# A change to a kernel

A Trainium2 kernel in raw Bass. Each change is traced through the code before it is run; then its result is given, and at the end why.

## The inputs

From the reference program:

~~~python
D_MODEL = 1024
BATCH = 1
SEQ = 1024
DEPTH = 1
GRID_W = 64
CTX_LEN = 256
HEAD_DIM = 64
ATTN_WIDTH = D_MODEL // 2
N_Q_HEADS = ATTN_WIDTH // HEAD_DIM
N_KV_HEADS = N_Q_HEADS // 4
Q_PER_KV = N_Q_HEADS // N_KV_HEADS
KV_WIDTH = N_KV_HEADS * HEAD_DIM
WINDOW = 128
BLOCK = 128
ROPE_BASE = 10000.0
RWKV_WIDTH = D_MODEL // 2
RWKV_HEAD_DIM = 64
RWKV_HEADS = RWKV_WIDTH // RWKV_HEAD_DIM
DECAY_LORA = 32
ICLR_LORA = 32
GATE_LORA = 96
RWKV_IN_WIDTH = 3 * RWKV_WIDTH + DECAY_LORA + ICLR_LORA + GATE_LORA
SHORT_CONV = 3
N_BRANCHES = 2
IN_WIDTH = ATTN_WIDTH + 2 * KV_WIDTH + RWKV_IN_WIDTH + N_BRANCHES * D_MODEL
D_FF = 4 * D_MODEL
N_MOD = 6
NORM_EPS = 1e-6
LNX_EPS = 1e-5 * RWKV_HEAD_DIM
IN_SPLITS = [ATTN_WIDTH, ATTN_WIDTH + KV_WIDTH, ATTN_WIDTH + 2 * KV_WIDTH,
             ATTN_WIDTH + 2 * KV_WIDTH + RWKV_IN_WIDTH]
DEPTH_2 = 2
MEM_LEN = 256
N_MIX_HEADS = D_MODEL // HEAD_DIM
N_MEM_HEADS = 4
N_TOK_HEADS = N_MIX_HEADS - N_MEM_HEADS
Q_LORA = 384
def setup_inputs(seed=0):
    out = dict(first_inputs(seed))
    for name, value in second_inputs(seed + 1).items():
        if name != "x":
            out[name + "_2"] = value
    return out
def setup_inputs(seed=0):
    import zlib
    import numpy as np
    out = dict(_drawn_inputs(seed))
    spreads = {}
    factors = {'ctx': 4.648,
     'norm1_g': 3.715,
     'sink': 8.0,
     'decay_w0': 3.457,
     'decay_w2': 3.744,
     'k_k': 8.0,
     'k_a': 3.039,
     'lnx_w': 8.0,
     'lnx_b': 8.0,
     'mem_2': 3.66,
     'mla_q_norm_2': 8.0,
     'mla_w_uq_2': 3.113,
     'mla_kv_norm_2': 8.0,
     'lru_conv_b_2': 6.287,
     'lru_b_rgate_2': 64.0,
     'lru_b_igate_2': 64.0,
     'w_mem_kv_2': 3.545,
     'ln_g_2': 4.005,
     'ln_b_2': 3.443}
    for name, (base, spread) in spreads.items():
        noise = np.random.default_rng([zlib.crc32(name.encode()), seed]).standard_normal(out[name].shape)
        drawn = base * np.exp(spread * noise) if base else spread * noise
        out[name] = jnp.asarray(drawn.astype(out[name].dtype))
    for name, factor in factors.items():
        out[name] = (out[name] * factor).astype(out[name].dtype)
    return out
~~~

## The kernel

This version passes the check below. Parts that the changes do not touch are left out, as marked.

~~~python
from contextlib import ExitStack, contextmanager
import numpy as np
import concourse.bass as bass
from concourse import mybir
F32 = mybir.dt.float32
I32 = mybir.dt.int32
F32R = mybir.dt.float32r
ALU = mybir.AluOpType
ACT = mybir.ActivationFunctionType
AX_X = mybir.AxisListType.X
P = 128
D = 1024
KD = D // P
T = 1024
CT = 256
# ... lines 16 to 20 left out
PAIRS = RW // P
DL, IL, GL = 32, 32, 96
GRID_W = 64
# ... lines 24 to 27 left out
QL, KVL, QKN, QKR = 384, 256, 64, 32
QKD = QKN + QKR
TH, MH = 12, 4
TW = TH * HD
# ... lines 32 to 38 left out
BK = 32
SLOT = 8192
# ... lines 41 to 46 left out
AT_RAW = AT_Y + KD * ALL
# ... lines 48 to 55 left out
def rows(ap, t, width=P):
    return ap[bass.ds(t * width, width), :]
# ... lines 58 to 69 left out
        at, w = CONST[name]
# ... lines 71 to 87 left out
    half = QKR // 2
# ... lines 89 to 93 left out
    row = np.repeat(np.arange(T // GRID_W, dtype=np.float32), GRID_W)
# ... lines 95 to 104 left out
    before = (i[:, None] < i[None, :]).astype(np.int32)
# ... lines 106 to 127 left out
class Core:
    def __init__(self, nc, ctx, ins, out):
        self.nc, self.ins, self.out = nc, ins, out
# ... lines 131 to 136 left out
        self.gain = ctx.enter_context(nc.sbuf_tensor("gain", [P, 3, KD], F32))
        self.small = ctx.enter_context(nc.sbuf_tensor("small", [P, 64], F32))
        self.psum = ctx.enter_context(nc.psum_tensor("psum", [P, 8, 512], F32))
        self.stages, self.held = 0, None
        self.stored, self.stores = ctx.enter_context(nc.semaphore("stored")), 0
# ... lines 142 to 173 left out
        at, self.stores = self.stores, self.stores + 16 * n
        return self.stored, at
    def sp_storing(self, n):
        at, self.sp_stores = self.sp_stores, self.sp_stores + 16 * n
        return self.sp_stored, at
    def sem(self, name):
        self.sems += 1
        self.used.append(self.held.enter_context(self.nc.semaphore(f"{name}_{self.sems}")))
        return self.used[-1]
    def pair(self, name):
        return [self.sem(f"{name}{j}") for j in range(2)]
    def mat(self, name, parts=P):
        at, w = CONST[name]
        return self.mats[0:parts, at:at + w]
    def slot(self, first, *shape, at=0, parts=P):
        return self.view(F32, first, shape, at, parts)
# ... lines 190 to 192 left out
        n, at = int(np.prod(shape)), int(first * SLOT) + at
        if (at, n, dtype) not in self.places:
# ... lines 195 to 205 left out
        at = PARAM_ROWS[name] + j
# ... lines 207 to 210 left out
    nc, ins = C.nc, C.ins
    raw = C.slot(0, PARAM_TILES, P, at=AT_RAW + T * KD + D)
    loaded, cleared, turned, C.params_ready = (C.sem(n) for n in ("loaded", "cleared", "turned", "params_ready"))
# ... lines 214 to 265 left out
def alternate(order, *programs):
    for which in order:
        next(programs[which])
def start_rows(C, yT):
    nc, ins = C.nc, C.ins
    NT = ALL // P
    raw_x, raw_c = C.slot(0, T // P, D, at=AT_RAW), C.slot(0, CT // P, D, at=AT_STAGE)
    junk = C.slot(0, 1, D, at=AT_RAW + T // P * D)[:, 0, :]
    ssq, rstd = C.cols[:, 0:NT], C.cols[:, 16:16 + NT]
    squared, rooted, dstep, turned, copied = (C.sem(n) for n in ("squared", "rooted", "dstep", "turned", "copied"))
    x_ready = [C.sem(f"x_ready{t}") for t in range(NT)]
    C.turned = turned
    def raw(t):
        return raw_c[:, t, :] if t < CT // P else raw_x[:, t - CT // P, :]
    first = FirstModulation(C)
# ... lines 281 to 347 left out
    def __init__(self, C):
        self.C = C
        self.w = C.slot(0, KD, self.COLS * self.WC)
        self.flat = C.slot(0, 1, self.WC, at=KD * self.COLS * self.WC)[:, 0, :]
        self.open, self.silu, self.cleared, self.product, self.flat_ready, self.turned, self.added = (
            C.sem(n) for n in ("m_open", "m_silu", "m_cleared", "m_product", "m_flat", "m_turned", "m_added"))
        self.w_ready = [C.sem(f"m_w{k}") for k in range(KD)]
        self.gate = C.cols[:, 32:48].rearrange("p (v k) -> p v k", v=2)
        self.cond = C.params[:, PARAM_ROWS["c_rows"]:PARAM_ROWS["c_rows"] + 2 * KD].rearrange("p (v k) -> p v k", v=2)
        C.gained = C.sem("gained")
    def clear(self, pool):
        self.C.nc.gpsimd.memset(self.flat, 0.0).then_inc(self.cleared, 1)
    def load(self, sp):
        for k in range(KD):
            sp.dma_start(self.w[:, k, :], self.C.ins["w_ada"][0, k * P:(k + 1) * P, 0:self.COLS * self.WC])\
                .then_inc(self.w_ready[k], 16)
# ... lines 364 to 391 left out
        C, nc = self.C, self.C.nc
# ... lines 393 to 410 left out
    C.h_ready = C.sem("h_ready")
    shifted = C.slot(0, 4, 512, at=AT_RAW)
# ... lines 413 to 432 left out
def weight_tile(w, kt, hi, lo, pieces, store, width=P, by_token=False, halves=1):
# ... lines 434 to 437 left out
        self.C, self.tiles, self.one_bank = C, tiles, one_bank
# ... lines 439 to 441 left out
        self.done, self.evac, self.w_split, self.stage_free, self.stored, self.padded = (
            C.sem(n) for n in ("done", "evac", "w_split", "stage_free", "l_stored", "padded"))
# ... lines 444 to 448 left out
        self.slots = len(self.steps) + 2
# ... lines 450 to 454 left out
        tiles, G, sent = self.tiles, len(self.tiles), [0]
        def load(g):
            if g >= 2:
                sp.wait_ge(self.w_split, 2 * (g - 1))
            for dst, src in tiles[g]["src"](self.raw[:, g % 2, 0:tiles[g]["kt"], :]):
                sp.dma_start(dst, src).then_inc(self.w_ready[g % 2], 16)
        def store(g):
            if g >= 1:
                sp.wait_ge(self.stored, sent[0])
                sp.sem_inc(self.stage_free, 1)
            sp.wait_ge(self.evac, self.until[g])
            for dst, src in tiles[g]["store"](self.stage[:, g % 2, :]):
                sp.dma_start(dst, src).then_inc(self.stored, 16)
                sent[0] += 16
# ... lines 469 to 483 left out
        nc, tiles = self.C.nc, self.tiles
# ... lines 485 to 505 left out
        C, last = self.C, {}
# ... lines 507 to 540 left out
        nc, C = self.C.nc, self.C
# ... lines 542 to 563 left out
class Prepare:
# ... lines 565 to 578 left out
        self.C, self.rw, self.chunked, self.v_chunked = C, rw, chunked, v_chunked
        self.bonus, self.gate_in, self.blocks = bonus, gate_in, blocks
# ... lines 581 to 587 left out
        first = place[0]
# ... lines 589 to 600 left out
        self.slots = self.LEAD + self.PER * (self.ITEMS - 1) + self.DEPTH
        self.at = {"dve": {}, "act": {}, "pe": {}}
# ... lines 603 to 615 left out
        self.loaded = {x: C.sem(f"loaded_{x}") for x in ("hw", "hg", "r", "k", "v")}
        self.outs = C.pair("outs")
        self.diag_out, self.diag_done, self.finished = (C.sem(n) for n in ("diag_out", "diag_done", "finished"))
# ... lines 619 to 627 left out
        C, ins, H = self.C, self.C.ins, self.HALF
        at, dv = self.at, self.at["dve"]
# ... lines 630 to 640 left out
        def load(n, x):
            if n >= 1:
                sp.wait_ge(self.dstep, self.last_conv(n - 1, x))
            r0 = "rkv".index(x) * RW + n // 2 * P
            w = H + 4 if n % 2 == 0 else H + 2
            sp.dma_start(self.raw[x][:, 0:w], self.rw[r0:r0 + P, (n % 2) * (H + 2):(n % 2) * (H + 2) + w])\
                .then_inc(self.loaded[x], 16)
# ... lines 648 to 693 left out
        C, nc = self.C, self.C.nc
        dv, ac, pv = self.at["dve"], self.at["act"], self.at["pe"]
        tt, ts, stt = nc.vector.tensor_tensor, nc.vector.tensor_scalar, nc.vector.scalar_tensor_tensor
        count = [0]
# ... lines 698 to 795 left out
    def pair(self, bank):
        return self.C.psum[:, bank:bank + 2, :].rearrange("p a b -> p (a b)")[:, 0:self.HALF]
    def scalar(self, act):
        C, nc = self.C, self.C.nc
# ... lines 800 to 858 left out
    def tensor(self, pe):
        C, H = self.C, self.HALF
# ... lines 861 to 919 left out
    def __init__(self, C, prep, blocks, inv, inv_t):
        self.C, self.prep = C, prep
        self.blocks = blocks.rearrange("n r c -> n (r c)")
        self.inv, self.inv_t = (a.rearrange("n r c -> n (r c)") for a in (inv, inv_t))
        n = BK * BK
        self.N, self.Y, self.tmp = (C.solve[:, x:x + w] for x, w in ((0, n), (n, n), (2 * n, n // 4)))
        self.Yt = self.N
        self.fetched, self.sstep, self.sent = (C.sem(x) for x in ("fetched", "sstep", "sent"))
        self.OPS = 2 * (BK - 1) + 3
        self.slots = self.BATCH * self.SLOTS + 1
# ... lines 930 to 943 left out
        for dst, src in ((self.inv, self.Y), (self.inv_t, self.Yt)):
# ... lines 945 to 951 left out
        count = [0]
# ... lines 953 to 984 left out
        self.C, self.prep, self.lin, self.lin_free = C, prep, lin, lin_free
# ... lines 986 to 1004 left out
        self.end = place[0]
        self.UNITS = (T // P) * (NQ // 2)
        self.slots = self.LEAD + 2 * self.UNITS + 5
# ... lines 1008 to 1030 left out
        C, ins = self.C, self.C.ins
# ... lines 1032 to 1064 left out
        C = self.C
# ... lines 1066 to 1146 left out
        C, nc = self.C, self.C.nc
# ... lines 1148 to 1188 left out
        C, nc = self.C, self.C.nc
        tt, ts, stt = nc.vector.tensor_tensor, nc.vector.tensor_scalar, nc.vector.scalar_tensor_tensor
# ... lines 1191 to 1262 left out
def front(C, tiles, one_bank, rw, chunked, v_chunked, bonus, gate_in, blocks, inv, inv_t, window):
# ... lines 1264 to 1268 left out
    LIN, PREP, WIN, SOLVE = range(4)
    first_single = lin.first_slot(one_bank)
    START = 15
    order = []
# ... lines 1273 to 1335 left out
class Attend:
    DEPTH = PV = 2
    def __init__(self, C, pairs, y_hi, y_lo, at):
        self.C, self.pairs, self.y_hi, self.y_lo = C, pairs, y_hi, y_lo
# ... lines 1340 to 1346 left out
        self.end = place[0]
# ... lines 1348 to 1350 left out
        C = self.C
        self.G = 2 * len(self.units)
        self.slots = self.G + 3
        self.first = [0]
# ... lines 1355 to 1362 left out
        self.loaded, self.sent = C.pair(f"{mark}_loaded"), [0, 0]
# ... lines 1364 to 1386 left out
        cols = slice(512 * (b // 4), 512 * (b // 4) + 512)
# ... lines 1388 to 1394 left out
    def sync(self, sp):
        last = T // P
        for p, m in enumerate(self.pairs):
            j = p % 2
            if p >= 2:
                sp.wait_ge(self.pv, last * (p - 1))
                sp.wait_ge(self.evac, last * (p - 1))
            for dst, src in m["load"](self.q[:, j], self.k[:, j], self.v[:, j], self.gate[:, j, :]):
                sp.dma_start(dst, src).then_inc(self.loaded[j], 16)
                self.sent[j] += 16
            m["loaded"] = self.sent[j]
    def tensor(self, pe):
        C = self.C
# ... lines 1408 to 1459 left out
    def vector(self, dve):
        nc, C = self.C.nc, self.C
# ... lines 1462 to 1488 left out
        done = 0
        def low(u):
            nonlocal done
            for p, cols, y in self.finished(u):
                row = self.pairs[p]["row"]
# ... lines 1494 to 1511 left out
    def scalar(self, act):
        nc, C = self.C.nc, self.C
        def expo(g):
# ... lines 1515 to 1519 left out
            ps = self.score_at(g % 2)
# ... lines 1521 to 1547 left out
def mixer(C, q96, kn, krope, v2, gate, qm, km, vm, y_hi, y_lo):
    def latent(p):
        def load(q, k, v, g):
            moves = [(q[0:QKD, e, :], q96[(2 * p + e) * QKD:(2 * p + e + 1) * QKD, :]) for e in range(2)]
            for e in range(2):
                h = 2 * p + e
                moves += [(k[0:QKN, e, :], kn[h * QKN:(h + 1) * QKN, :]), (k[QKN:QKD, e, :], krope)]
            return moves + [(v, v2[:, p * P:(p + 1) * P].rearrange("(a p) n -> p a n", p=P)),
                            (g, gate[p * P:(p + 1) * P, :])]
        return dict(row=p, load=load, causal=True, scale=float(QKD) ** -0.5, q=lambda q, e: q[0:QKD, e, :],
                    k=lambda k, e: k[0:QKD, e, :])
    def memory(p):
        def load(q, k, v, g):
            r = slice(p * P, (p + 1) * P)
            return [(q[:, 0, :], qm[r, :]), (k[:, 0, 0:256], km[r, :]),
                    (v[:, 0:2, :], vm[:, r].rearrange("(a p) n -> p a n", p=P)),
                    (g, gate[TW + p * P:TW + (p + 1) * P, :])]
        return dict(row=TW // P + p, load=load, causal=False, keys=256, scale=float(HD) ** -0.5,
                    q=lambda q, e: q[64 * e:64 * e + 64, 0, :], k=lambda k, e: k[64 * e:64 * e + 64, 0, 0:256])
# ... lines 1567 to 1569 left out
NCH = ALL // CH
CC = CT // CH
def recurrence(C, chunked, v_chunked, inv, inv_t, ysum, xT):
    nc, ins = C.nc, C.ins
    NU = 2 * 2 * PAIRS
    at = [0]
# ... lines 1576 to 1591 left out
    at[0] = 4 * SLOT + PAIRS * T
# ... lines 1593 to 1616 left out
    order = [(s, c) for s in range(NCH) for c in [(s, CC - 1 - s if s < CC else NCH + CC - 1 - s)]]
# ... lines 1618 to 1627 left out
    def half(e):
        return slice(64 * e, 64 * e + 64)
    def state(s, d, e):
        return SI[:, 2 * (s % 2) + d, e, :].rearrange("p (q v) -> p q v", v=HD)
    with C.block() as block:
        @block.gpsimd
        def _(pool):
# ... lines 1635 to 1638 left out
            def load(m):
                a = (2 * KD + m) * P
                pool.dma_start(ada[:, m % 2], ins["w_ada"][0, :, a:a + P].rearrange("(k p) n -> p k n", p=P))\
                    .then_inc(ada_ready[m % 2], 16)
# ... lines 1643 to 1851 left out
        def _(act):
# ... lines 1853 to 1863 left out
            for s, cs in order:
                for k, (x, d) in enumerate(TURNS):
                    n = ag_of(s, k)
                    act.wait_ge(ag, n + 1)
                    ps = C.psum[:, 2 + n % 2, :]
# ... lines 1869 to 1998 left out
class Chain:
    AHEAD = 4
    def __init__(self, C, tiles, at, stage, hidden):
        self.C, self.tiles, self.stage, self.hidden = C, tiles, stage, hidden
# ... lines 2003 to 2008 left out
        self.w_ready, self.evac = (C.pair(n) for n in ("w_ready", "evac"))
        self.totalled = C.sem("totalled")
        self.stored, self.sent = [C.sem(f"c_stored{j}") for j in range(len(stage))], [0] * len(stage)
        self.e_ready = [C.sem(f"e_ready{j}") for j in range(self.AHEAD)]
        self.count = {}
# ... lines 2014 to 2024 left out
        self.slots = len(tiles) + 1
    def gate_tiles(self):
        return [n for n, t in enumerate(self.tiles) if t["kind"] in ("gate", "gate_add")]
    def sync(self, sp):
        tiles = self.tiles
        def load(n):
            if "cut" in tiles[n]:
                return
            if n >= 2:
                sp.wait_ge(self.w_split, 2 * (n - 1))
            for dst, src in tiles[n]["src"](self.raw[:, n % 2, 0:tiles[n]["kt"], :]):
                sp.dma_start(dst, src).then_inc(self.w_ready[n % 2], 16)
        def store(n):
            t = tiles[n]
            if t["kind"] in ("store", "silu"):
                sp.wait_ge(self.evac[n % 2], n // 2 + 1)
                for dst, r in t["dst"]:
                    sp.dma_start(dst, self.stage[t["buf"]][r, :]).then_inc(self.stored[t["buf"]], 16)
        load(0)
        load(1)
        for n in range(len(tiles)):
            if n >= 1:
                if n + 1 < len(tiles):
                    load(n + 1)
                store(n - 1)
            yield
        store(len(tiles) - 1)
        for j, total in enumerate(self.sent):
            if total:
                sp.wait_ge(self.stored[j], total)
        yield
    def gpsimd(self, pool):
        nc, tiles = self.C.nc, self.tiles
        parts = [0, 0]
# ... lines 2059 to 2061 left out
            if "cut" in tiles[n]:
                raw, width, (sem, at) = tiles[n]["cut"]
# ... lines 2064 to 2066 left out
                parts[j] += 16 * tiles[n].get("parts", 1)
# ... lines 2068 to 2080 left out
    def tensor(self, pe):
        C = self.C
        for n, t in enumerate(self.tiles):
# ... lines 2084 to 2087 left out
            ps = C.psum[:, j, :]
# ... lines 2089 to 2098 left out
    def scalar(self, act):
        nc, C, tiles = self.C.nc, self.C, self.tiles
# ... lines 2101 to 2111 left out
        for n, t in enumerate(tiles):
            j, kind = n % 2, t["kind"]
            ps = C.psum[:, j, :]
# ... lines 2115 to 2157 left out
    def vector(self, dve):
        nc, C = self.C.nc, self.C
        tt, stt = nc.vector.tensor_tensor, nc.vector.scalar_tensor_tensor
        for n, t in enumerate(self.tiles):
            j, kind = n % 2, t["kind"]
            ps = C.psum[:, j, :]
# ... lines 2164 to 2209 left out
class Norms:
    def __init__(self, C, chain, norms, bank):
        self.C, self.chain, self.norms, self.bank = C, chain, norms, bank
        self.n_sum, self.n_root, self.n_rec, self.n_scaled, self.n_hi, self.n_ready = (
            C.sem(n) for n in ("n_sum", "n_root", "n_rec", "n_scaled", "n_hi", "n_ready"))
        adds = first = 0
        for m in norms:
            adds, m["first"] = adds + m["kt"] - 1, first
            m["adds"], first = adds, first + m["kt"]
    def per(self, m):
        return 1 + -(-m["kt"] // 2)
    def tensor(self, pe):
        C = self.C
        for i, m in enumerate(self.norms):
            pe.wait_ge(self.chain.acc_done, m["adds"])
            pe.matmul(C.psum[:, self.bank, :], C.mat("ones"), m["acc"], start=True, stop=True).then_inc(self.n_sum, 1)
            for _ in range(self.per(m)):
                yield
    def scalar(self, act):
        nc, C = self.C.nc, self.C
        for i, m in enumerate(self.norms):
            act.wait_ge(self.n_sum, i + 1)
            nc.scalar.activation(m["acc"], C.psum[:, self.bank, :], ACT.Sqrt, scale=1.0 / (m["kt"] * P),
                                 bias=C.cols[:, 48:49]).then_inc(self.n_root, 1)
# ... lines 2234 to 2265 left out
class Readout:
    SUB = 7
    def __init__(self, C, ysum, bonus, gate_in, hi, lo, y, sq, rstd, bon, sgate, g2):
        self.C, self.ysum, self.bonus, self.gate_in, self.hi, self.lo = C, ysum, bonus, gate_in, hi, lo
        self.y, self.sq, self.rstd, self.bon, self.sgate, self.g2 = y, sq, rstd, bon, sgate, g2
        (self.summed, self.centred, self.squared, self.varied, self.rooted, self.inverted, self.scaled, self.biased,
         self.opened, self.y_hi, self.ready, self.b_ready, self.g_ready) = (C.sem("o_" + n) for n in (
             "summed", "centred", "squared", "varied", "rooted", "inverted", "scaled", "biased", "opened", "y_hi",
             "ready", "b_ready", "g_ready"))
        self.gate_done, self.gated = C.sem("o_gate_done"), C.sem("o_gated")
        self.N = 4
        self.slots = 1 + self.N * self.SUB
# ... lines 2278 to 2325 left out
    def scalar(self, act):
# ... lines 2327 to 2335 left out
        for c in range(self.N):
            for n, q, a in self.units(c):
# ... lines 2338 to 2340 left out
                nc.scalar.activation(self.rstd[n % 2], C.psum[:, 4 + n % 2, :], ACT.Sqrt, scale=1.0 / HD,
                                     bias=C.cols[:, 49:50]).then_inc(self.rooted, 1)
# ... lines 2343 to 2351 left out
    def vector(self, dve):
        nc, C = self.C.nc, self.C
        tt, stt = nc.vector.tensor_tensor, nc.vector.scalar_tensor_tensor
# ... lines 2355 to 2395 left out
class Tables:
    STEPS = 18
    def __init__(self, C, cos, sin, temps):
        self.C, self.cos, self.sin, self.temps = C, cos, sin, temps
        self.loaded, self.seq, self.ready = (C.sem("t_" + n) for n in ("loaded", "seq", "ready"))
    def sync(self, sp):
        sp.dma_start(self.temps[1].bitcast(I32), self.C.ins["positions_2"].broadcast_to([P, T]))\
            .then_inc(self.loaded, 16)
    def vector(self, dve):
        ts, stt = self.C.nc.vector.tensor_scalar, self.C.nc.vector.scalar_tensor_tensor
# ... lines 2406 to 2427 left out
    def scalar(self, act):
        for _ in range(self.STEPS - 1):
            yield
        act.wait_ge(self.seq, self.STEPS)
        for out in (self.sin, self.cos):
            self.C.nc.scalar.activation(out, out, ACT.Sin).then_inc(self.ready, 1)
        yield
class Ropes:
    def __init__(self, C, chain, tables, units, tmp, bank):
        self.C, self.chain, self.tables, self.units, self.tmp, self.bank = C, chain, tables, units, tmp, bank
        self.turned, self.taken, self.roped, self.stored = (C.sem("r_" + n) for n in (
            "turned", "taken", "roped", "stored"))
    def sync(self, sp):
        sent = 0
        for i, (n, x, seg, dst) in enumerate(self.units):
            sp.wait_ge(self.roped, 2 * i + 2)
            for d, r in dst:
                sp.dma_start(d, x[r, :]).then_inc(self.stored, 16)
                sent += 16
            if i == len(self.units) - 1:
                sp.wait_ge(self.stored, sent)
            yield
    def tensor(self, pe):
        for i, (n, x, seg, dst) in enumerate(self.units):
            pe.wait_ge(self.chain.evac[n % 2], n // 2 + 1)
            if i:
                pe.wait_ge(self.taken, i)
            pe.matmul(self.C.psum[:, self.bank, :], self.C.mat("rot32"), x, start=True, stop=True)\
                .then_inc(self.turned, 1)
            yield
# ... lines 2458 to 2469 left out
class Values:
    def __init__(self, C, chain, norm, base, free_at, z_hi, z_lo, raw, loaded, at, v2):
        self.C, self.chain, self.norm, self.base, self.free_at, self.z_hi, self.z_lo, self.raw, self.loaded, self.v2 = (
            C, chain, norm, base, free_at, z_hi, z_lo, raw, loaded, v2)
        self.w_hi, self.w_lo = (C.slot_r(0, 2, TW, at=at + x * 2 * TW) for x in range(2))
        self.stage = C.slot(0, 2, TW, at=at + 4 * TW)
        self.split, self.done, self.left = (C.sem("v_" + n) for n in ("split", "done", "left"))
        self.stored = C.pair("v_stored")
    def sync(self, sp):
        yield
        for t in range(T // P):
            sp.wait_ge(self.left, 2 * t + 2)
            sp.dma_start(rows(self.v2, t), self.stage[:, t % 2, :]).then_inc(self.stored[t % 2], 16)
            if t == T // P - 1:
                for j in range(2):
                    sp.wait_ge(self.stored[j], 16 * (T // P // 2))
            yield
    def gpsimd(self, pool):
# ... lines 2488 to 2490 left out
        pool.wait_ge(self.chain.done, self.free_at)
        nc.gpsimd.tensor_copy(hi, self.raw).then_inc(self.split, 1)
        pool.wait_ge(self.split, 1)
        nc.gpsimd.tensor_tensor(lo, self.raw, hi.bitcast(F32), ALU.subtract).then_inc(self.split, 1)
        yield
    def tensor(self, pe):
        yield
        pe.wait_ge(self.split, 2)
        for t in range(T // P):
            pe.wait_ge(self.norm.n_ready, self.base[t // (T // P // 2)])
# ... lines 2501 to 2503 left out
            for c in range(2):
                ps, cols = self.C.psum[:, 2 + 2 * (t % 2) + c, 0:TW // 2], slice(c * TW // 2, (c + 1) * TW // 2)
# ... lines 2506 to 2510 left out
                mm.then_inc(self.done, 1)
            yield
    def scalar(self, act):
        yield
        for t in range(T // P):
            if t >= 2:
                act.wait_ge(self.stored[t % 2], 16 * (t // 2))
            for c in range(2):
                act.wait_ge(self.done, 2 * t + c + 1)
# ... lines 2520 to 2526 left out
def trunk(C, xT, ysum, ya, gates, bonus, gate_in, q96, kn, krope, v2, gate, qm):
    nc, ins = C.nc, C.ins
    SEG = T // 512
# ... lines 2530 to 2535 left out
    parts = [C.slot(s, KD, 512, at=KD * 512) for s in (1, 5)]
# ... lines 2537 to 2539 left out
    half = C.slot(4, 6, 2 * PAIRS * P)
# ... lines 2541 to 2545 left out
    ya_in, ya_split, ya_ready = C.pair("ya_in"), C.sem("ya_split"), C.sem("ya_ready")
# ... lines 2547 to 2671 left out
    norm = Norms(C, chain, norms, 7)
# ... lines 2673 to 2679 left out
    LIN, OUT, NORM, TABLE, ROPE, VALUE, HELD = range(7)
# ... lines 2681 to 2702 left out
    def hold(sp):
        sp.wait_ge(chain.done, first_z + 16)
# ... lines 2705 to 2707 left out
    def load_positions(sp):
        sp.wait_ge(chain.done, first_z)
# ... lines 2710 to 2712 left out
    with C.block() as block:
# ... lines 2714 to 2721 left out
        def _(pool):
            first = order.index(VALUE)
# ... lines 2724 to 2730 left out
        def _(act):
            steps = out.scalar(act)
            next(steps)
            for s in range(SEG):
                act.wait_ge(ya_in[s], 16)
                for k in range(PAIRS):
                    nc.scalar.activation(ya_hi[:, k, seg(s)], ya_raw[:, k, seg(s)], ACT.Copy).then_inc(ya_split, 1)
            act.wait_ge(ya_ready, SEG * PAIRS)
# ... lines 2739 to 2741 left out
        def _(dve):
# ... lines 2743 to 2749 left out
            for s in range(SEG):
                for k in range(PAIRS):
                    dve.wait_ge(ya_split, PAIRS * s + k + 1)
                    nc.vector.tensor_tensor(ya_lo[:, k, seg(s)], ya_raw[:, k, seg(s)],
                                            ya_hi[:, k, seg(s)].bitcast(F32), ALU.subtract).then_inc(ya_ready, 1)
            alternate([x for x in order[1:] if x not in (VALUE, HELD)], chain.vector(dve), steps, norm.vector(dve),
                      tables.vector(dve), rope.vector(dve))
class LayerNorms:
    def __init__(self, C, chain, units):
        self.C, self.chain, self.units = C, chain, units
        (self.total, self.cent, self.sq, self.added, self.var, self.root, self.rec, self.scaled, self.shifted,
         self.hi, self.ready) = (C.sem("l_" + n) for n in (
             "total", "cent", "sq", "added", "var", "root", "rec", "scaled", "shifted", "hi", "ready"))
        self.mean_ps, self.var_ps = C.psum[:, 2, :], C.psum[:, 3, :]
        self.slots = 7
    def tensor(self, pe):
        ones = self.C.mat("ones")
        for i, m in enumerate(self.units):
# ... lines 2768 to 2775 left out
            pe.matmul(self.var_ps, ones, m["rstd"], start=True, stop=True).then_inc(self.var, 1)
            for _ in range(self.slots - 3):
                yield
    def scalar(self, act):
        nc, C = self.C.nc, self.C
        for i, m in enumerate(self.units):
            def square(k):
# ... lines 2783 to 2787 left out
                nc.scalar.activation(m["sq"][k % 2] if k else m["rstd"], m["x"](k), ACT.Square).then_inc(self.sq, 1)
            def shift(k):
                act.wait_ge(self.scaled, KD * i + k + 1)
                nc.scalar.activation(m["x"](k), m["x"](k), ACT.Identity, bias=m["bias"](k)).then_inc(self.shifted, 1)
                if m["hi"]:
                    act.wait_ge(self.shifted, KD * i + k + 1)
                    nc.scalar.activation(m["hi"](k), m["x"](k), ACT.Copy).then_inc(self.hi, 1)
# ... lines 2795 to 2801 left out
            act.wait_ge(self.var, i + 1)
# ... lines 2803 to 2812 left out
    def vector(self, dve):
        tt = self.C.nc.vector.tensor_tensor
        for i, m in enumerate(self.units):
# ... lines 2816 to 2818 left out
            def add(k):
# ... lines 2820 to 2822 left out
                tt(m["rstd"], m["rstd"], m["sq"][k % 2], ALU.add).then_inc(self.added, 1)
# ... lines 2824 to 2826 left out
            def low(k):
                if m["hi"]:
                    dve.wait_ge(self.hi, KD * i + k + 1)
                    tt(m["lo"](k), m["x"](k), m["hi"](k).bitcast(F32), ALU.subtract).then_inc(self.ready, 1)
# ... lines 2831 to 2844 left out
            self.C.nc.vector.reciprocal(m["rstd"], m["rstd"]).then_inc(self.rec, 1)
# ... lines 2846 to 2856 left out
class Lru:
    PRE = 28
    def __init__(self, C, chain, norm, u, gate, hi, lo, at, blocks, u_tile, gate_tile):
# ... lines 2860 to 2872 left out
    def prelude_vector(self, dve):
        C, NT = self.C, self.NT
# ... lines 2875 to 2877 left out
        tt, ts, stt = C.nc.vector.tensor_tensor, C.nc.vector.tensor_scalar, C.nc.vector.scalar_tensor_tensor
# ... lines 2879 to 2907 left out
    def clear(self, pool):
        nc = self.C.nc
        pool.wait_ge(self.norm.ready, 2 * KD)
        nc.gpsimd.memset(self.blocks, 0.0).then_inc(self.cleared, 1)
        nc.gpsimd.memset(self.C.cols[:, 50:51], 1e-30).then_inc(self.cleared, 1)
        yield
    def load(self, sp):
        sp.wait_ge(self.cleared, 2)
        for x, w in enumerate(("lru_w_rgate_2", "lru_w_igate_2")):
            for e in range(2):
                sp.dma_start(self.blocks[64 * e:64 * e + 64, x, :, 64 * e:64 * e + 64],
                             self.C.ins[w][0, :, :, :].rearrange("(t e) i j -> e i t j", e=2)[e, :, :, :])\
                    .then_inc(self.b_ready, 16)
        yield
# ... lines 2922 to 2939 left out
    def scalar(self, act):
        nc, C, NT = self.C.nc, self.C, self.NT
        def tap(t):
# ... lines 2943 to 2947 left out
            nc.scalar.activation(self.xc[:, t % 2], self.u[:, t, :], ACT.Identity, scale=C.par("lru_conv", 18 + t),
                                 bias=C.par("lru_conv_b", t)).then_inc(self.tapped, 1)
        for i in range(NT + 3):
            t = i - 2
            if 0 <= t < NT:
                act.wait_ge(self.sq, t + 1)
                r = self.R[:, t % 2]
                nc.scalar.activation(r, r, ACT.Sqrt, scale=-1.0, bias=C.cols[:, 50:51]).then_inc(self.root, 1)
            t = i - 1
            if 0 <= t < NT:
# ... lines 2958 to 2961 left out
                for x, (dst, bias) in enumerate(((self.R, "lru_b_r"), (self.Ig, "lru_b_i"))):
                    nc.scalar.activation(dst[:, b], C.psum[:, 2 + 4 * x:4 + 4 * x, :].rearrange("p a b -> p (a b)"),
                                         ACT.Sigmoid, bias=C.par(bias, t)).then_inc(self.sig, 1)
            t = i - 2
            if 0 <= t < NT:
                act.wait_ge(self.gated, t + 1)
                nc.scalar.activation(self.hi[:, t, :], self.R[:, t % 2], ACT.Copy).then_inc(self.y_hi, 1)
# ... lines 2969 to 2983 left out
    def vector(self, dve):
        nc, C, NT = self.C.nc, self.C, self.NT
        tt, stt = nc.vector.tensor_tensor, nc.vector.scalar_tensor_tensor
        for i in range(NT + 3):
# ... lines 2988 to 3015 left out
            if 0 <= t < NT:
                dve.wait_ge(self.y_hi, t + 1)
                tt(self.lo[:, t, :], self.R[:, t % 2], self.hi[:, t, :].bitcast(F32), ALU.subtract)\
                    .then_inc(self.ready, 1)
            t = i - 1
            if 0 <= t < NT:
                b = t % 2
                dve.wait_ge(self.exped, 3 * t + 3)
                stt(self.R[:, b], self.u[:, t, :], 1.0, self.R[:, b], ALU.add, ALU.mult).then_inc(self.sq, 1)
            yield
class Recall(Attend):
    DEPTH = PV = 1
    EARLY = 16
    def __init__(self, C, km, vm, chain, q, gate, y_hi, y_lo, tiles, q_tile, gate_tile):
        self.C, self.chain, self.qs, self.gates, self.y_hi, self.y_lo = C, chain, q, gate, y_hi, y_lo
        self.q_tile, self.gate_tile = q_tile, gate_tile
        self.keys, self.vals = (tiles[:, 512 * x:512 * x + 512].rearrange("p (a n) -> p a n", a=2) for x in range(2))
        self.prob, self.probT = (tiles[:, 512 * x:512 * x + 512].rearrange("p (a n) -> p a n", a=2) for x in (2, 3))
        self.y = tiles[:, 2048:2304].rearrange("p (a n) -> p a n", a=2)
        self.km, self.vm = km, vm
        self.units = [(p, 4 * s + b) for s in range(2) for p in range(2) for b in range(4)]
        self.pairs = [dict(row=TW // P + p, causal=False, keys=256, scale=float(HD) ** -0.5) for p in range(2)]
        self.begin("r")
# ... lines 3039 to 3054 left out
    def finished(self, u):
        p, b = self.units[u]
        return [(p, slice(P * b, P * b + P), self.y[:, u % 2, :])]
    def arrived(self, pe, g):
        p, b = self.units[g // 2]
        if g == 0:
            pe.wait_ge(self.loaded[0], 32)
# ... lines 3062 to 3066 left out
    def opened(self, dve, u):
        p, b = self.units[u]
        if u >= 2:
            dve.wait_ge(self.lo_done, u - 1)
        if b % 4 == 0:
            n = self.gate_tile(p, b // 4)
            dve.wait_ge(self.chain.evac[n % 2], n // 2 + 1)
# ... lines 3074 to 3110 stand in the diff
    nc, ins = C.nc, C.ins
    SEG, W0, L, W1 = T // 512, 0, 2 * KD, 6 * KD
    y_hi, y_lo = C.slot_r(1, KD, T), C.slot_r(2, KD, T)
    u, gates = C.slot(1, KD, T), C.slot(2, KD, T)
    h_hi, h_lo = ([C.slot_r(3 + s, KD, 512, at=x * KD * 512) for s in range(SEG)] for x in range(2))
    small = [C.slot(5, 1, 512, at=512 * x)[:, 0, :] for x in range(4)]
    sq = [C.slot(5, 1, 512, at=512 * x - SLOT)[:, 0, :] for x in (14, 15)]
    blocks = C.slot(5, 2, TW // P, P)
    a = mixer(C, q96, kn, krope, v2, gate, qm, km[0], vm[0], y_hi, y_lo)
    rank = {m["row"]: x for x, m in enumerate(a.pairs)}
# ... lines 3121 to 3126 left out
    def half(s):
        return (lambda k: h_hi[s][:, k, :]), (lambda k: h_lo[s][:, k, :])
    tiles = []
    def output(l):
        for s in range(SEG):
            hi, lo = operand(y_hi, y_lo, s)
# ... lines 3133 to 3138 stand in the diff
    lists = [u_cols + q_cols + gate_cols[NT:] + gate_cols[:NT],
             u_cols[:1] + [x for t in range(1, NT) for x in (u_cols[t], gate_cols[t - 1])] + gate_cols[NT - 1:NT] + q_cols +
             gate_cols[NT:]]
    index = {}
    output(0)
    for s in range(SEG):
        hi, lo = half(s)
        for x, t in lists[s]:
            index[x, t, s] = len(tiles)
            at = {"u": t, "g": NT + t, "q": NT + KD + t}[x]
            dst = {"u": u[:, t, seg(s)], "g": gates[:, t, seg(s)], "q": u[:, (NT + t) % KD, seg(s)]}[x]
            tiles.append(dict(src=cols(wl, at), kt=KD, hi=hi, lo=lo, kind="silu_to" if x == "g" else "keep", dst=dst, s=s))
    output(1)
    chain = Chain(C, tiles, 5 * SLOT + 2048, [], None)
    def par(name, j):
        return lambda k: C.par(name, j + k)
    def x_of(s):
# ... lines 3156 to 3169 stand in the diff
        return lambda k: (lru.ready, k + 1) if k < NT else (mem.lo_done, 8 * s + 4 * (k - NT) + 4)
    for s in range(SEG):
        tiles[W0 + KD * s]["ready"] = mixed(s)
        tiles[L + 2 * KD * s]["ready"] = lambda k, s=s: (norm.ready, KD * s + k + 1)
        tiles[W1 + KD * s]["ready"] = rejoined(s)
    LIN, NORM, LRU, MEM, OUT, HELD = range(6)
    order = []
    mem_left = mem.slots
# ... lines 3178 to 3184 stand in the diff
            order.append(HELD)
        if L + 10 <= n < L + 16:
            x = 3 if n < L + 14 else 2
            order += [MEM] * x
            mem_left -= x
        if n in lru_at:
            order.append(LRU)
        if n == W1 - 2:
            order += [MEM] * 6
# ... lines 3194 to 3202 stand in the diff
    with C.block() as block:
        @block.sync
# ... lines 3205 to 3213 stand in the diff
        @block.tensor
        def _(pe):
            for _ in a.tensor(pe):
# ... lines 3217 to 3236 stand in the diff
        C.ends = ctx.enter_context(nc.sbuf_tensor("ends", [P, 2, 2, PAIRS, NCH], F32))
        C.decay = ctx.enter_context(nc.sbuf_tensor("decay", [P, 2, PAIRS, NCH], F32))
        C.solve = ctx.enter_context(nc.sbuf_tensor("solve", [P, 2 * BK * BK + BK * BK // 4], F32))
        C.sil = ctx.enter_context(nc.sbuf_tensor("sil", [P, KD, 2], F32))
        C.cols = ctx.enter_context(nc.sbuf_tensor("cols", [P, 64], F32))
        C.omka = ctx.enter_context(nc.sbuf_tensor("omka", [P, PAIRS], F32))
# ... lines 3243 to 3245 left out
        gain = lambda n: (lambda k: C.gain[:, n, k:k + 1])
# ... lines 3247 to 3251 left out
        gates = C.scratch("gates", 2 * D, T)
# ... lines 3253 to 3258 left out
        blocks, inv, inv_t = (C.scratch(n, 2 * NCH * 2 * PAIRS * CH // BK, BK, BK) for n in ("blocks", "inv", "inv_t"))
        mem_hi, mem_lo = (full_r(0, KD, 256, at=SLOTS * SLOT - x * KD * 256) for x in (2, 1))
        yT = full(0, KD, ALL, at=AT_Y)
        h_hi, h_lo = full_r(0, KD, ALL), full_r(0, KD, ALL, at=KD * ALL)
        both = [(0, CT, 1), (CT, 512, CT + 3), (CT + 512, 512, CT + 515)]
        latent = both[1:]
        def column(c0, pieces, store, width=P, by_token=False, halves=1):
            return weight_tile(w_in[:, c0:c0 + width], KD, h_hi, h_lo, pieces, store, width, by_token, halves)
        def memory(l, c0, store, by_token):
            return weight_tile(ins["w_mem_kv_2"][l, :, c0:c0 + P], KD, mem_hi, mem_lo, [(0, 256, 0)], store, P, by_token)
# ... lines 3269 to 3279 left out
        tiles = [column(C_HW, both, padded(rw, 3 * RW, DL + IL), DL + IL),
                 column(C_HG, both, padded(rw, 3 * RW + DL + IL, GL), GL)]
        for q in range(PAIRS):
            tiles += [column(C_R + x * RW + q * P, both, padded(rw, x * RW + q * P)) for x in (1, 0, 2)]
        tiles += [column(C_K, both, padded(kraw, 0)),
                  column(C_V, [(a, n, a) for a, n in chunks(ALL)], token_rows, by_token=True)]
        tiles += [column(C_Q + t * P, latent, lat_rows(qraw, t * P)) for t in range(AW // P)]
        gate_tiles = [column(C_G + t * P, latent, lat_rows(gates, t * P), halves=2) for t in range(2 * D // P)]
# ... lines 3288 to 3316 left out
def kernel(**inputs):
# ... lines 3318 to 3323 left out
    for name, a in given.items():
        arrays[f"in_{name}"] = a
        ins[name] = nc.dram_tensor(f"in_{name}", a.shape, mybir.dt.from_np(a.dtype), kind="ExternalInput").ap()
# ... lines 3327 to 3330 left out
~~~

## The check

Each version is built for the chip and then run in the instruction-level simulator with its race detector on. The run must end, and the outputs must be finite and agree with the reference within bounds. A version can fail by a data race, a semaphore race, a deadlock, NaN or inf, wrong values, a read of memory that it has not written, or a refusal by the build. The simulator fills memory that was never written with NaN and refuses most reads of bytes that still belong to an earlier tile. The race detector takes semaphore waits and drains, with what follows from them, as order. Queue order serves between TensorE's matmuls and transposes, except in the row-tile case below; on another engine it does not order a compute instruction's write after an earlier compute instruction's read, whatever the distance. It also counts as data races, when nothing orders them, two engines on one PSUM bank and 32-partition quadrant, reads included; two matmuls from different row tiles of one tiling mode into one bank and quadrant; and two Pool instructions in which different Q7 cores both read or both write the same 16 partitions, the cores being counted from each operand's start partition. A wait on an engine's compute instruction covers its earlier compute instructions. Most reads of SBUF or PSUM bytes last written under another tensor's name are refused, padding included.

## Change 1, to the kernel above

~~~diff
--- before.py
+++ after.py
@@ -3074,37 +3074,78 @@
     def sync(self, sp):
         sp.dma_start(self.keys, self.km.rearrange("(a p) n -> p a n", p=P)).then_inc(self.loaded[0], 16)
         sp.dma_start(self.vals, self.vm.rearrange("(a p) n -> p a n", p=P)).then_inc(self.loaded[0], 16)
-class TurnOut:
-    def __init__(self, C, norm, x, out, at):
-        self.C, self.norm, self.x, self.out = C, norm, x, out
+class NormOut:
+    BUFS = 3
+    def __init__(self, C, chain, x, gain, bias, out, first, at):
+        self.C, self.chain, self.x, self.gain, self.bias, self.out, self.first = C, chain, x, gain, bias, out, first
         self.nat = C.slot(0, 2, D, at=at)
-        self.turned, self.copied = C.sem("t_turned"), C.sem("t_copied")
-        self.stored = C.pair("t_stored")
-        self.slots = T // P
+        self.g, self.b = (C.slot(0, 1, D, at=at + (2 + j) * D)[:, 0, :] for j in range(2))
+        stats = C.slot(0, 2, 24, at=at + 4 * D)
+        self.parts, self.mean, self.var, self.rstd = (stats[:, :, a:a + n] for a, n in ((0, 12), (12, 1), (13, 1), (14, 1)))
+        self.both = stats[:, :, 12:14]
+        (self.turned, self.counted, self.joined, self.rooted, self.inverted, self.centred, self.finished) = (
+            C.sem("t_" + n) for n in ("turned", "counted", "joined", "rooted", "inverted", "centred", "finished"))
+        self.loaded, self.stored = C.sem("t_loaded"), C.pair("t_stored")
+        self.blocks = T // P
+    def turned_at(self, t, q):
+        return self.C.psum[:, 2 + 2 * (t % self.BUFS) + q, :]
     def tensor(self, pe):
         C = self.C
-        for t in range(T // P):
-            pe.wait_ge(self.norm.shifted, KD * (3 + t // 4))
-            if t >= 2:
-                pe.wait_ge(self.copied, 2 * t - 2)
+        for t in range(self.blocks):
+            for n in (self.first + KD * (t // 4) + KD - 2, self.first + KD * (t // 4) + KD - 1):
+                pe.wait_ge(self.chain.evac[n % 2], n // 2 + 1)
+            if t >= self.BUFS:
+                pe.wait_ge(self.centred, t - self.BUFS + 1)
             for q in range(2):
                 for k in range(4):
-                    mm = pe.transpose(C.psum[:, 4 + 2 * (t % 2) + q, k * P:(k + 1) * P],
-                                      self.x[:, 4 * q + k, P * t:P * t + P], C.mat("ident"))
+                    mm = pe.transpose(self.turned_at(t, q)[:, k * P:(k + 1) * P], self.x[:, 4 * q + k, P * t:P * t + P],
+                                      C.mat("ident"))
                 mm.then_inc(self.turned, 1)
             yield
     def scalar(self, act):
-        for t in range(T // P):
+        for t in range(self.blocks):
+            act.wait_ge(self.joined, t + 1)
+            self.C.nc.scalar.activation(self.rstd[:, t % 2], self.var[:, t % 2], ACT.Sqrt, bias=self.C.cols[:, 48:49])\
+                .then_inc(self.rooted, 1)
+            yield
+    def vector(self, dve):
+        nc = self.C.nc
+        stt = nc.vector.scalar_tensor_tensor
+        def count(t):
+            for q in range(2):
+                dve.wait_ge(self.turned, 2 * t + q + 1)
+                nc.vector.bn_stats(self.parts[:, t % 2, 6 * q:6 * q + 6], self.turned_at(t, q)).then_inc(self.counted, 1)
+            dve.wait_ge(self.counted, 2 * t + 2)
+            nc.vector.bn_aggr(self.both[:, t % 2], self.parts[:, t % 2]).then_inc(self.joined, 1)
+        def apply(t):
+            y, r = self.nat[:, t % 2], self.rstd[:, t % 2]
+            dve.wait_ge(self.rooted, t + 1)
+            nc.vector.reciprocal(r, r).then_inc(self.inverted, 1)
+            if t == 0:
+                dve.wait_ge(self.loaded, 32)
             if t >= 2:
-                act.wait_ge(self.stored[t % 2], 16 * (t // 2))
-            for q in range(2):
-                act.wait_ge(self.turned, 2 * t + q + 1)
-                self.C.nc.scalar.activation(self.nat[:, t % 2, 512 * q:512 * q + 512],
-                                            self.C.psum[:, 4 + 2 * (t % 2) + q, :], ACT.Copy).then_inc(self.copied, 1)
+                dve.wait_ge(self.stored[t % 2], 16 * (t // 2))
+            dve.wait_ge(self.joined, t + 1)
+            ps = self.C.psum[:, 2 + 2 * (t % self.BUFS):4 + 2 * (t % self.BUFS), :].rearrange("p a b -> p (a b)")
+            stt(y, ps, self.mean[:, t % 2], self.g, ALU.subtract, ALU.mult).then_inc(self.centred, 1)
+            dve.wait_ge(self.inverted, t + 1)
+            dve.wait_ge(self.centred, t + 1)
+            stt(y, y, r, self.b, ALU.mult, ALU.add).then_inc(self.finished, 1)
+        half = self.blocks // 2
+        for t in range(self.blocks):
+            count(t)
+            if t % half:
+                apply(t - 1)
+            if t % half == half - 1:
+                apply(t)
             yield
     def sync(self, sp):
-        for t in range(T // P):
-            sp.wait_ge(self.copied, 2 * t + 2)
+        sp.wait_ge(self.chain.done, self.first)
+        for dst, row in ((self.g, self.gain), (self.b, self.bias)):
+            sp.dma_start(dst, row.broadcast_to([P, D])).then_inc(self.loaded, 16)
+        yield
+        for t in range(self.blocks):
+            sp.wait_ge(self.finished, t + 1)
             sp.dma_start(rows(self.out, t), self.nat[:, t % 2]).then_inc(self.stored[t % 2], 16)
             yield
 def rest(C, h, q96, kn, krope, v2, gate, qm, km, vm, out):
@@ -3133,6 +3174,8 @@
             for t in range(KD):
                 tiles.append(dict(src=cols(ins["w_out_2"][l, :, :], t), kt=KD, hi=hi, lo=lo, kind="alpha", nth=t,
                                   x=h[:, t, seg(s)], prev=h[:, max(t - 1, 0), seg(s)], into=small[s], s=s))
+                if l == 1:
+                    tiles[-1]["nth"] = 0
     NT = TW // P
     wl = ins["lru_w_in_2"][0, :, :]
     u_cols, gate_cols, q_cols = ([(x, t) for t in r] for x, r in (("u", range(NT)), ("g", range(KD)), ("q", range(2))))
@@ -3156,14 +3199,14 @@
         return lambda k: h[:, k, seg(s)]
     norm = LayerNorms(C, chain, [
         dict(x=x_of(s), acc=small[s], rstd=small[2], sq=sq, gain=par("ln_g", 8 * l), bias=par("ln_b", 8 * l),
-             hi=half(s)[0] if l == 0 else None, lo=half(s)[1] if l == 0 else None) for l in range(2) for s in range(SEG)])
+             hi=half(s)[0], lo=half(s)[1]) for l in range(1) for s in range(SEG)])
     lru = Lru(C, chain, norm, u, gates, y_hi, y_lo, 3 * SLOT, blocks, lambda t: index["u", t, 1],
               lambda t: [index["g", t, s] for s in range(SEG)])
     mem = Recall(C, km[1], vm[1], chain, u[:, NT:KD, :], gates[:, NT:KD, :], y_hi, y_lo, C.solve,
                  lambda p, s: index["q", p, s], lambda p, s: index["g", NT + p, s])
     early = mem.EARLY - 2
     lru.banks_free, mem.banks_free = [(mem.copied, early), (mem.evac, early // 2 - 1)], (lru.sig, 2 * NT)
-    turned = TurnOut(C, norm, h, out, 3 * SLOT)
+    last = NormOut(C, chain, h, ins["ln_g_2"][1:2, :], ins["ln_b_2"][1:2, :], out, W1, 4 * SLOT)
     def mixed(s):
         return lambda k: (a.lo_done, 2 * rank[k] + s + 1)
     def rejoined(s):
@@ -3178,7 +3221,7 @@
     lru_at = [L + 2 * KD + x for x in (1, 3, 5, 7, 9, 10, 11, 12, 13)]
     for n in range(chain.slots):
         order.append(LIN)
-        for s, end in enumerate((W0 + KD, W0 + 2 * KD, W1 + KD)):
+        for s, end in enumerate((W0 + KD, W0 + 2 * KD)):
             if end <= n < end + norm.slots:
                 order.append(NORM)
         if n == L + 10:
@@ -3194,9 +3237,11 @@
             mem_left -= 6
         if n == W1 - 1:
             order += [MEM] * mem_left
-    for x in range(max(norm.slots, T // P)):
-        order += [NORM] * (x < norm.slots) + [OUT] * (x < T // P // 2)
-    order += [OUT] * (T // P // 2)
+        if n >= W1 + KD and (n - W1 - KD) % 2 == 1:
+            order.append(OUT)
+    order += [OUT] * (last.blocks - order.count(OUT))
+    stores = [x for x in order if x in (LIN, HELD, OUT)]
+    stores.insert(stores.index(OUT), OUT)
     assert order.count(LRU) == lru.slots and order.count(MEM) == mem.slots
     def only(*kinds):
         return [x for x in order if x in kinds]
@@ -3205,9 +3250,9 @@
         def _(sp):
             mem.sync(sp)
             a.sync(sp)
-            alternate(only(LIN, HELD, OUT), chain.sync(sp), None, None, None, turned.sync(sp), lru.load(sp))
+            alternate(stores, chain.sync(sp), None, None, None, last.sync(sp), lru.load(sp))
             for j in range(2):
-                sp.wait_ge(turned.stored[j], 16 * (T // P // 2))
+                sp.wait_ge(last.stored[j], 16 * (last.blocks // 2))
         @block.gpsimd
         def _(pool):
             alternate(only(LIN, HELD), chain.gpsimd(pool), None, None, None, None, lru.clear(pool))
@@ -3217,20 +3262,21 @@
                 pass
             pe.wait_ge(a.evac, len(a.units))
             alternate(only(LIN, NORM, LRU, MEM, OUT), chain.tensor(pe), norm.tensor(pe), lru.tensor(pe), mem.tensor(pe),
-                      turned.tensor(pe))
+                      last.tensor(pe))
         @block.scalar
         def _(act):
             for _ in a.scalar(act):
                 pass
             lru.prelude_scalar(act)
             alternate(only(LIN, NORM, LRU, MEM, OUT), chain.scalar(act), norm.scalar(act), lru.scalar(act),
-                      mem.scalar(act), turned.scalar(act))
+                      mem.scalar(act), last.scalar(act))
         @block.vector
         def _(dve):
             for _ in a.vector(dve):
                 pass
             lru.prelude_vector(dve)
-            alternate(only(LIN, NORM, LRU, MEM), chain.vector(dve), norm.vector(dve), lru.vector(dve), mem.vector(dve))
+            alternate(only(LIN, NORM, LRU, MEM, OUT), chain.vector(dve), norm.vector(dve), lru.vector(dve),
+                      mem.vector(dve), last.vector(dve))
 def block_kernel(nc, ins, out, stop=None):
     with ExitStack() as ctx:
         C = Core(nc, ctx, ins, out)
~~~

### Trace

1. Hunks in order.
 - `TurnOut` becomes `NormOut`. It has `nat`, `g`, `b` and `stats`, the semaphores `turned, counted, joined, rooted, inverted, centred, finished, loaded, stored`, and PSUM banks 2 to 7 in three pairs.
 - Tiles of `l == 1` get `nth` 0.
 - `norm` keeps only the `l == 0` units.
 - `last` is placed at `4 * SLOT` with `first = W1`.
 - NORM is dropped for the second layer. OUT is mixed among the last LIN slots, and SP gets its own list `stores` with one more OUT.
 - SP, PE, ACT and DVE now drive `last`, and DVE gets OUT for the first time.

2. Space at `4 * SLOT`. `nat` takes 2048 words, `g` and `b` 1024 each, `stats` 48, so 4144 words in all, inside slot 4 (8192 words). Slot 4 holds `h_hi[1]` and `h_lo[1]`. Their last readers are the L tiles with s = 1, all numbered below W1. The loads of `g` and `b` wait `self.chain.done, self.first`, that is W1 finished tiles. DVE's writes into `nat` and `stats` follow `turned`, whose transposes sit behind those matmuls on PE. Lru starts at `3 * SLOT` while slot 4 is still read, so it should stay below; its layout is left out.

3. Are the statistics read before they are written? `parts[:, t % 2, 0:12]` is written by two `bn_stats`, with a wait on `counted` of `2 * t + 2`, then `bn_aggr` writes words 12 and 13. ACT waits `joined` and writes word 14. DVE waits `rooted` and then takes the reciprocal. The second `stt` waits `inverted` and `centred`. `g` and `b` are covered by the wait on `loaded` of 32 at t = 0. Every byte has a writer under its own view.

4. Two-deep reuse of the statistics: count(2) writes parity 0 in DVE trip 2, and apply(0) ran in trip 1. The last reader of `mean` for t = 0 is the first `stt`, followed by a wait on `centred` of 1. The reader of `r` is the second `stt` of apply(0), which has no wait before count(2). Count(2) does not write word 14, but ACT does for t = 2 after `joined` of 3. That increment comes from a later DVE instruction than the second `stt`, and a wait on it covers earlier ones. ACT's read of `var` for t = 0 is covered by DVE's wait on `rooted` of 1.

5. PSUM pairs: t = 3 reuses banks 2 and 3. PE waits `centred` of 1, whose `stt` is the last reader of the pair for t = 0, and both `bn_stats` came before it. On DVE, apply(0) is in trip 1, so trip 3 is not needed for it.

6. Earlier users of banks 2 to 7: Lru's sigmoids read 2, 3, 6 and 7, and `lru.ready` covers them through tile W1. Recall's units all come before slot W1 in `order`. Transpose 0 waits `chain.evac` for tiles W1+6 and W1+7. Which engine evacuates kind "alpha" is left out, so the order against Recall's last PSUM reads cannot be fully seen.

7. `nth` = 0 for the last sixteen tiles: this presumably drops the running sum that no norm now reads. The lines are left out. The units that remain belong to l = 0, whose sums come first.

8. Trip counts. `chain.slots` is W1 + 17, so n reaches W1 + 16. OUT falls after LIN n = W1+9, W1+11, W1+13 and W1+15, and four more are added at the end, making 8. PE, ACT and DVE each yield 8 times. `last.sync` yields 1 + 8 = 9 times, and `stores.insert(stores.index(OUT), OUT)` gives 9. The counts agree.

9. Where do SP's nine trips fall? The inserted OUT stands directly beside the first, so SP runs:
 - LIN W1+9: `load(n + 1)` issues the weights of tile W1+10;
 - OUT: waits `chain.done` W1 and loads `g` and `b`;
 - OUT: t = 0, `sp.wait_ge(self.finished, t + 1)`, so it waits for 1;
 - LIN W1+10: `load(n + 1)` would issue tile W1+11.

 The question is whether `finished` can reach 1 without the weights of tile W1+11.

10. On DVE `finished` is incremented in `apply`. Trip t = 0 runs count(0) only: `if t % half` is 0 % 4, which is false, and `t % half == half - 1` is false too. apply(0) runs in trip t = 1, the second OUT, after LIN W1+11. In that trip `count(t)` comes first with t = 1 and waits `turned` of 3 and 4.

11. On PE `turned` passes 2 only in trip t = 1, also the second OUT, after LIN W1+10 and LIN W1+11. `Chain.tensor` opens with `C = self.C` and `for n, t in enumerate(self.tiles):`, with no yield printed ahead of the loop. Its LIN number n therefore carries tile n, unless a yield hides in the left-out body. LIN W1+11 is the matmul of tile W1+11, which needs that tile's split weights, and these need its DMA.

12. The cycle closes. SP holds at `finished` >= 1 and has not issued `load(W1+11)`. Pool has no raw data for tile W1+11. PE holds before its matmul, `turned` stays at 2, DVE never reaches apply(0), and `finished` stays 0. SP's queue is in order, so the later load cannot pass the wait. DVE's own LIN W1+11, on the same reading, would hold as well.

13. Can another load path help? The only early loads are `load(0)` and `load(1)`, and after them the lead is one tile. Output tiles use `src=cols(...)` and carry no "cut". In the old order every OUT stood after all LIN slots, so SP had issued every load before its first store wait. If PE's chain and DVE's both ran one tile behind their slots, they would need only W1+10 at that point and the ring would open. The printed loop headers speak against that.

14. Weighing. Data hazards in the norm, its buffers and its PSUM pairs close on printed lines, apart from Recall's last reads and Lru's layout. The wait on `finished` ahead of the load of tile W1+11 is met on no schedule if PE's slot n carries tile n. The forecast is a hang near the first output block. The doubt is the left-out body of the chain loops.

Verdict before the run: it deadlocks (chance of passing: 24 in 100).

### Result

The version deadlocked.

~~~text
DeadlockException: Deadlock detected!
simulate(): machine quiescent with 17 timeline(s) still parked — deadlock:
  core 0 I-24477: parked on SemWait { wait: SyncWait { sync_type: semaphore, id: 166, ant_name: Some("t_finished_269"), wait_mode: sem_ge_imm, wait_value: Some(1), wait_reg: None }, receive_overhead_ns: 0 }
  core 0 I-24803: parked on SemWait { wait: SyncWait { sync_type: semaphore, id: 136, ant_name: Some("w_ready1_211"), wait_mode: sem_ge_imm, wait_value: Some(480), wait_reg: None }, receive_overhead_ns: 8 }
  core 0 I-28806: parked on SemWait { wait: SyncWait { sync_type: semaphore, id: 147, ant_name: Some("w_split_200"), wait_mode: sem_ge_imm, wait_value: Some(120), wait_reg: None }, receive_overhead_ns: 12 }
  core 0 I-30397: parked on SemWait { wait: SyncWait { sync_type: semaphore, id: 201, ant_name: Some("t_joined_265"), wait_mode: sem_ge_imm, wait_value: Some(2), wait_reg: None }, receive_overhead_ns: 8 }
  core 0 I-32313: parked on SemWait { wait: SyncWait { sync_type: semaphore, id: 148, ant_name: Some("done_199"), wait_mode: sem_ge_imm, wait_value: Some(60), wait_reg: None }, receive_overhead_ns: 7 }
[cut]
~~~

## Trying a fix

Steps 9 to 12 found it. SP is parked on `t_finished_269` at 1. With W1 = 48, `w_ready1_211` at 480, `w_split_200` at 120 and `done_199` at 60 all stand at tile 59, W1+11; `t_joined_265` at 2 is ACT's second trip. Stores must lag one OUT.

~~~diff
--- before.py
+++ after.py
@@ -3242,5 +3242,5 @@
     order += [OUT] * (last.blocks - order.count(OUT))
     stores = [x for x in order if x in (LIN, HELD, OUT)]
-    stores.insert(stores.index(OUT), OUT)
+    stores.append(OUT)
     assert order.count(LRU) == lru.slots and order.count(MEM) == mem.slots
     def only(*kinds):
~~~

SP's first OUT now only loads `g` and `b`. Its store waits for `finished` 1, 2 and 3 follow LIN W1+11, W1+13 and W1+15, the same slots as DVE's matching `apply` trips, with one further load issued where one exists. Nine trips remain, and buffer reuse needs only earlier stores. The remaining risk is a fault the hang hid: Recall's last PSUM reads, the left-out layout of Lru, or the left-out handling of `nth` 0. Chance of passing: 77 in 100.

The patched version passed the check.

The run confirms that the one moved OUT opens the ring and that no second fault showed in the check; the patched version was not run on a chip. The patch cures the fault. "Stores must lag one OUT" is too strong: the store of block 0 needs only to follow SP's LIN W1+10, and `apply(3)` runs in DVE's own trip 3.

## Why change 1 failed

The rule comes from the code and message: a wait in an engine's stream holds back that stream's later loads. Before the change every OUT stood after all LIN slots, so SP had issued each load before its first store wait. The Trainium skill's "Debugging Trainium Hangs" lists unsatisfiable semaphore waits as a cause of hangs, so a chip would hang too; not run there.

The trace in hindsight. Steps 9 to 12 decided it, and they hold. Step 8's count of nine SP trips proves only that the totals agree; the places of those trips made the hang, and the patched version keeps the nine.

Steps 11 and 13 left open whether PE's slot n carries tile n. The parks on `w_ready1_211`, `w_split_200` and `done_199`, all at tile 59, bear out that reading, though the loop bodies stay left out.

Step 7 rested on left-out lines ("presumably"). Step 2's place for Lru and step 6's order against Recall's last PSUM reads did too. The deadlock does not test those, but the patched version keeps these parts unchanged and passed the check with them.

To carry over. When output stores are moved in among weight loads on one in-order queue, find for each store's wait the last tile that its producers need or stand behind in their own queues, including any block by which a producer lags, and check that this tile's load is already issued ahead of the wait.
